# A change to a kernel

A Trainium2 kernel in Tile. Each change is traced through the code before it is run; then its result is given, and at the end why.

## The inputs

From the reference program:

~~~python
D_MODEL = 1024
BATCH = 1
SEQ = 512
DEPTH = 2
POOL_GROUPS = 4
POOL_WINDOWS = (2, 4, 8, 16)
POOL_WIDTH = 3 * D_MODEL // 8
POOL_GROUP_DIM = POOL_WIDTH // POOL_GROUPS
CONV_WIDTH = 3 * D_MODEL // 8
HEAD_DIM = 64
DIL_CONFIGS = ((128, 1), (512, 4), (2048, 16))
HEADS_PER_GROUP = 4
ATTN_HEADS = HEADS_PER_GROUP * len(DIL_CONFIGS)
ATTN_WIDTH = ATTN_HEADS * HEAD_DIM
ATTN_OUT_WIDTH = HEADS_PER_GROUP * HEAD_DIM
ROT_DIM = HEAD_DIM // 4
ROPE_THETA = 500000.0
QUERY_BLOCK = 128
N_BRANCHES = 3
IN_SPLITS = (POOL_WIDTH, CONV_WIDTH, CONV_WIDTH, CONV_WIDTH, ATTN_WIDTH, ATTN_WIDTH, ATTN_WIDTH, N_BRANCHES * D_MODEL)
IN_WIDTH = POOL_WIDTH + 3 * CONV_WIDTH + 3 * ATTN_WIDTH + N_BRANCHES * D_MODEL
MEM_LEN = 256
MEM_HEADS = 4
MEM_HEAD_DIM = D_MODEL // 8
MEM_WIDTH = MEM_HEADS * MEM_HEAD_DIM
D_FF = ((8 * D_MODEL // 3 + 127) // 128) * 128
CONV_K = 3
RMS_EPS = 1e-6
GRID_W = 64
CTX_LEN = 256
ROPE_THETA_2 = 10000.0
NORM_EPS = 1e-6
NEG_INF = -1e30
C_V = 64
def setup_inputs(seed=0):
    out = dict(first_inputs(seed))
    for name, value in second_inputs(seed + 1).items():
        if name != "x":
            out[name + "_2"] = value
    return out
def setup_inputs(seed=0):
    import zlib
    import numpy as np
    out = dict(_drawn_inputs(seed))
    spreads = {}
    factors = {'ada_b_2': 5.683,
     'norm_g_2': 3.206,
     'ab_sink_2': 64.0,
     'diff_lambda_2': 8.0,
     'diff_subln_g_2': 8.0,
     'mla_q_norm_g_2': 8.0,
     'mla_kv_norm_g_2': 7.593}
    for name, (base, spread) in spreads.items():
        noise = np.random.default_rng([zlib.crc32(name.encode()), seed]).standard_normal(out[name].shape)
        drawn = base * np.exp(spread * noise) if base else spread * noise
        out[name] = jnp.asarray(drawn.astype(out[name].dtype))
    for name, factor in factors.items():
        out[name] = (out[name] * factor).astype(out[name].dtype)
    return out
~~~

## The kernel

This version passes the check below. Parts that the changes do not touch are left out, as marked.

~~~python
import math
from contextlib import ExitStack
import numpy as np
import concourse.bass as bass
import concourse.tile as tile
from concourse import mybir
from concourse.masks import make_identity
from concourse._compat import with_exitstack
F32 = mybir.dt.float32
R = mybir.dt.float32r
BF = mybir.dt.bfloat16
BF16 = mybir.dt.np(BF)
# ... lines 13 to 29 left out
class Fill:
    def __init__(self, hold=0.0):
        self.gens, self.owed, self.hold = [], 0.0, hold
    def add(self, key, gen):
        self.gens.append((key, gen))
# ... lines 35 to 40 left out
    def run(self, ns):
        self.owed += ns
        while self.gens and self.owed > 0:
            cost = self._one()
            self.owed -= cost
            if not cost and self.owed < self.hold:
                break
    def need(self, key):
        while any(k == key for k, _ in self.gens):
            self._one()
        self.owed = min(self.owed, 0.0)
    def drain(self):
        while self.gens:
            self._one()
def drain(gen):
    for _ in gen:
        pass
class Net:
    def __init__(self, tc, ctx, I, out):
        self.tc, self.nc, self.I, self.out = tc, tc.nc, I, out
# ... lines 61 to 67 left out
    def pool(self, ctx, name, bufs=1, **kw):
        return ctx.enter_context(self.tc.tile_pool(name=name, bufs=bufs, reuse_waits="tile", **kw))
    def psum_pools(self, ctx, **bufs):
        pool = self.pool(ctx, "psum", space=PSUM)
        self.banks = {tag: (pool, n) for tag, n in bufs.items()}
    def open_ring(self):
        self.ringctx = ExitStack()
        self.psum_pools(self.ringctx, ps=4)
    def psum(self, tag="ps"):
        pool, n = self.banks[tag]
        return pool.tile([P, 2, 512] if tag in ("ps", "S") else [P, 512], F32, name=tag, bufs=n)
    def copy(self, out, in_, scale=1.0):
        return self.nc.scalar.activation(out, in_, AF.Copy, scale=scale)
    def sub(self, out, a, b):
        return self.nc.vector.tensor_tensor(out, a, b, op=ALU.subtract)
    def split(self, hi, lo, src):
        self.copy(hi, src)
        self.sub(lo, src, f32(hi))
    def split_scaled(self, hi, lo, src, s):
        self.copy(hi, src, scale=s)
        self.nc.vector.scalar_tensor_tensor(lo, src, s, f32(hi), op0=ALU.mult, op1=ALU.subtract)
    def wload(self, src, pool=None):
        n = src.shape[1]
        pool = pool or self.wp
        raw = self.rawp.tile([P, 1024], F32, name="raw")
        hi = pool.tile([P, 1024], R, name="whi")
        lo = pool.tile([P, 1024], R, name="wlo")
        self.nc.sync.dma_start(raw[:, :n], src)
        self.split(hi[:, :n], lo[:, :n], raw[:, :n])
        return hi, lo
    def mm3(self, ps, l, r, first, last):
        mm = self.nc.tensor.matmul
        mm(ps, lhsT=l[0], rhs=r[0], start=first, stop=False)
        mm(ps, lhsT=l[0], rhs=r[1], start=False, stop=False)
# ... lines 102 to 108 stand in the diff
        self.nc.sync.dma_start(g, row.partition_broadcast(P))
        return g
    def rstd(self, src, n=D, junk=None):
        nc = self.nc
        s = "" if junk is None else "x"
        if junk is None:
            junk = self.jk.tile([P, D], BF, name="junk")
        ms = self.sm.tile([P, 1], F32, name="ms" + s)
        nc.scalar.activation(junk[:, :n], src, AF.Square, scale=n ** -0.5, accum_out=ms)
        r = self.sm.tile([P, 1], F32, name="rstd" + s)
        nc.gpsimd.tensor_scalar(r, ms, 1.0, EPS, op0=ALU.mult, op1=ALU.add)
        nc.gpsimd.tensor_tensor(r, r, self.mhalf, op=ALU.pow)
        return r
    def at(self, hT, t):
        if len(hT) == 4 and t > 3:
            hT, t = hT[2:], t - 4
        c = slice(t * P, (t + 1) * P)
        return hT[0][..., c], hT[1][..., c]
    def to_T(self, src, hT, t, shift=None, whole=False):
        ps = self.psum("ps" if "ps" in self.banks else "S")
        for kc in range(KC):
            self.nc.tensor.transpose(ps[:, kc // 4, (kc % 4) * P : (kc % 4 + 1) * P], src[:, kc * P : (kc + 1) * P], self.ident)
        hi, lo = self.at(hT, t)
        v = ps.rearrange("p a (k t) -> p (a k) t", k=4)
        if shift is not None:
            for k0 in range(0, KC, 4):
                for kc in range(k0, k0 + 4):
                    self.nc.scalar.activation(hi[:, kc], v[:, kc], AF.Identity, bias=shift[:, kc : kc + 1])
                for kc in range(k0, k0 + 4):
                    self.nc.vector.scalar_tensor_tensor(lo[:, kc], v[:, kc], shift[:, kc : kc + 1], f32(hi[:, kc]), op0=ALU.add, op1=ALU.subtract)
        elif whole:
# ... lines 140 to 143 left out
    def prenorm(self, x, g, hT, t, shift=None, whole=False):
# ... lines 145 to 148 left out
    def postnorm(self, x, y, g, psum=False, last=False):
# ... lines 150 to 152 left out
        if psum and not last:
            stt(yg, y, r, g, op0=ALU.mult, op1=ALU.mult)
            self.nc.gpsimd.tensor_tensor(x, x, yg, op=ALU.add)
            return
        (self.nc.vector if last else self.nc.gpsimd).tensor_tensor(yg, y, g, op=ALU.mult)
        stt(x, yg, r, x, op0=ALU.mult, op1=ALU.add)
# ... lines 159 to 164 left out
        hT = self.new_hT()
        whole = (name, l) == ("norm_mix_pre", 0)
        return hT, lambda t: self.prenorm(self.x[t], g, hT, t, whole=whole)
    def lead2(self, l, i, hT, gp=None):
# ... lines 169 to 187 left out
    def projT(self, ps, unit, hT, kcs, col=0, n=S, w=P, off=0, first=True, last=True):
        for i, kc in enumerate(kcs):
            c = off + i * col
            self.mm3(ps, (unit[0][:, c : c + w], unit[1][:, c : c + w]), (hT[0][:, kc, :n], hT[1][:, kc, :n]),
                     first and i == 0, last and i == len(kcs) - 1)
    def out_part(self, acts, wsrc, tiles, yps, first, last, epi):
        units = [self.wload(w) for w in wsrc]
        def part(t, y):
# ... lines 196 to 198 left out
            else:
                self.nc.vector.tensor_tensor(yps[t], yps[t], y, op=ALU.add)
                if last:
                    epi(t, yps[t])
        self.out_tiles(acts, units, tiles, part)
    def out_tiles(self, acts, units, tiles, epi):
        for t in tiles:
            ps = self.psum()
            for i, (a, u) in enumerate(zip(acts, units)):
# ... lines 208 to 236 left out
    def rope1(self):
        nc, I = self.nc, self.I
# ... lines 239 to 241 left out
        with self.tc.tile_pool(name="ropetmp", bufs=1) as tp:
# ... lines 243 to 258 left out
            for unit in (256.0, 1.0):
                nc.vector.tensor_scalar(n, r, 1.0 / (2 * math.pi * unit), big, op0=ALU.mult, op1=ALU.add)
                nc.vector.tensor_scalar(n, n, big, None, op0=ALU.subtract)
                for q in pieces:
                    nc.vector.scalar_tensor_tensor(r, n, -q * unit, r, op0=ALU.mult, op1=ALU.add)
# ... lines 264 to 267 left out
            nc.vector.tensor_scalar(a, a, -1.0, math.pi / 2, op0=ALU.mult, op1=ALU.add)
            nc.scalar.activation(self.cos2[:, :, 0:8], a, AF.Sin)
            nc.vector.tensor_copy(self.cos2[:, :, 8:16], self.cos2[:, :, 0:8])
            nc.scalar.activation(self.sin2[:, :, 8:16], r, AF.Sin)
            nc.vector.tensor_scalar(self.sin2[:, :, 0:8], self.sin2[:, :, 8:16], -1.0, None, op0=ALU.mult)
    def consts1(self):
        self.poolc = self.c1.tile([P, 3, 2, 17], F32, name="poolc")
        self.nc.sync.dma_start(self.poolc, self.I["poolc"])
    def masks1(self, pool):
        self.mask1 = pool.tile([P, 4, 768], BF, name="mask1")
        self.nc.sync.dma_start(self.mask1, self.I["mask1"])
    def tok_proj(self, hT, wsrc, tiles, n, evac, nk=KC, tags=("p",)):
        ws = [self.wload(wsrc[u]) for u in range((nk + 1) // 2)]
        tiles, todo = list(tiles), []
        for i, t in enumerate(tiles):
            self.ready(t)
            tag = tags[i % len(tags)]
            if i:
                yield 0.0
            ps = (self.psum()[:, 0] if tag == "ps" else self.psum(tag))[:, :n]
            hi, lo = self.at(hT, t)
            for kc in range(nk):
                w, k = ws[kc // 2], kc % 2
                self.mm3(ps, (hi[:, kc], lo[:, kc]),
                         (w[0][:, k * n : k * n + n], w[1][:, k * n : k * n + n]), kc == 0, kc == nk - 1)
                if kc == nk // 2 and t != tiles[-1]:
                    self.ready(tiles[i + 1])
                yield 1.27 * n
            r = evac(t, ps)
            if callable(r):
                todo.append(r)
            if len(todo) > 2:
                todo.pop(0)()
        for r in todo:
# ... lines 302 to 314 stand in the diff
        return pool.tile([P, D], F32, name=name)
    def nmax(self, sv, sink=None, mask=None):
        nm = self.sm.tile([P, 1], F32, name="nm")
        if mask is None:
            self.nc.vector.tensor_reduce(nm, sv, axis=AX.X, op=ALU.min)
        else:
            self.nc.vector.tensor_tensor_reduce(sv, sv, mask, 1.0, FAR, ALU.add, ALU.min, nm)
        if sink is not None:
            self.nc.vector.tensor_tensor(nm, nm, self.nsink[:, sink : sink + 1], op=ALU.min)
        return nm
    def exps(self, sv, nm, n, sink=None):
        nc = self.nc
        Pt = self.ptile()[:, :n]
        den = self.sm.tile([P, 1], F32, name="den")
        nc.scalar.activation(Pt, sv, AF.Exp, bias=nm, scale=-1.0, accum_out=den)
        if sink is not None:
            es = self.sm.tile([P, 1], F32, name="es")
            nc.scalar.activation(es, self.sink[:, sink : sink + 1], AF.Exp, bias=nm)
            nc.vector.tensor_tensor(den, den, es, op=ALU.add)
        nc.vector.reciprocal(den, den)
        return Pt, den
    def norm_probs(self, Pt, r):
        self.nc.gpsimd.tensor_scalar(Pt, Pt, r, 1.0, op0=ALU.mult, op1=ALU.mult)
    def probs_T(self, Pt, nk):
        nc = self.nc
        PT = self.ptp.tile([P, 6, P], F32, name="PT")[:, :nk]
        k0 = 0
        for i, n in enumerate(((nk + 1) // 2, nk // 2)):
            ps = self.psum("T")
            for k in range(n):
                nc.tensor.transpose(ps[:, k * P : (k + 1) * P], Pt[:, (k0 + k) * P : (k0 + k + 1) * P], self.ident)
            src = ps[:, : n * P].rearrange("p (k q) -> p k q", k=n)
# ... lines 347 to 352 left out
    def pv_pair(self, o, PTs, vs):
        nk = PTs[0].shape[1]
        for k in range(nk):
            for h in range(2):
                self.nc.tensor.matmul(o[64 * h : 64 * h + 64], lhsT=vs(h, k), rhs=PTs[h][:, k], start=k == 0, stop=k == nk - 1)
    def proj1(self, l, p, hT, g, tags):
        nc, W = self.nc, self.I["w_qkv"]
        tt = nc.vector.tensor_tensor
        for w, name in enumerate("qk"):
            tok = self.work.tile([P, 4, 384], F32, name="tok")
            yield from self.tok_proj(hT, W[l, p, w], range(4), 384, lambda t, ps: self.copy(tok[:, t], ps), tags=tags)
            U = tok.rearrange("p b (h d) -> p b h d", d=64)
            A = self.work.tile([P, 4, 6, 16], F32, name="ropeA")
            B = self.work.tile([P, 4, 6, 16], F32, name="ropeB")
            for b in range(4):
                cb = self.cos2[:, b].unsqueeze(1).to_broadcast([P, 6, 16])
                tt(A[:, b], U[:, b, :, 0:16], cb, op=ALU.mult)
                tt(B[:, b, :, 0:8], U[:, b, :, 8:16], self.sin2[:, b, 0:8].unsqueeze(1).to_broadcast([P, 6, 8]), op=ALU.mult)
                tt(B[:, b, :, 8:16], U[:, b, :, 0:8], self.sin2[:, b, 8:16].unsqueeze(1).to_broadcast([P, 6, 8]), op=ALU.mult)
                tt(U[:, b, :, 0:16], A[:, b], B[:, b], op=ALU.add)
            s = -(64 ** -0.5) if w == 0 else 1.0
            g[name + "0"] = t0 = self.qk.tile([P, 2, 512], R, name="qk")
            g[name + "12"] = t12 = self.qk.tile([P, 2, 512], F32, name="qk")
            for j in range(3):
                yield 0.0
                ps = self.psum(tags[j % len(tags)])
                for b in range(4):
                    nc.tensor.transpose(ps[:, b * P : (b + 1) * P], tok[:, b, j * P : (j + 1) * P], self.ident)
                    yield 109
                if j == 0:
                    self.split_scaled(t0[:, 0], t0[:, 1], ps, s)
                else:
                    self.copy(t12[:, j - 1], ps, scale=s)
        g["v"] = vt = self.work.tile([P, 4, 384], F32, name="vt", bufs=2)
        yield from self.tok_proj(hT, W[l, p, 2], range(4), 384, lambda t, ps: self.copy(vt[:, t], ps), tags=tags)
    def items1(self, p, g, fill, oT):
        mm = self.nc.tensor.matmul
        sh = {}
        out = []
        def item(b):
            st = {}
            both = [slice(0, 64), slice(64, 128)]
            qs = slice(b * P, (b + 1) * P)
            def qk():
                if b == 0:
                    fill.need(p)
                q0, k0, q12, k12 = g["q0"], g["k0"], g["q12"], g["k12"]
# ... lines 400 to 406 stand in the diff
            def soft():
                st["P"] = []
                for s, nm in zip(st["s"], st["nm"]):
                    Pt, r = self.exps(s, nm, 768)
                    self.norm_probs(Pt, r)
                    st["P"].append(Pt)
            def tr():
                sh[b] = [self.probs_T(Pt, 6) for Pt in st["P"]]
            def pv():
                v = g["v"]
                o = self.psum("p")[:, :P]
                def vs(hh, k):
                    c = hh * 64 + (max(k - 3, 0)) * P
                    return v[:, k if k < 4 else b, c : c + 64]
                self.pv_pair(o, sh[b], vs)
                self.copy(oT[:, qs], o)
            return (qk, soft, tr, pv)
        return [item(b) for b in range(4)]
    def shifts(self, dst, src, k):
        if k in (1, 2):
            return [(dst[:, k:4, :], src[:, 0 : 4 - k, :]), (dst[:, 0:k, 1:], src[:, 4 - k : 4, : P - 1])]
        j = k // 4
        return [(dst[:, :, j:], src[:, :, : P - j])]
    def heads(self, u, k):
        return u[:, 0:k, 0:1] if k in (1, 2) else u[:, :, 0 : k // 4]
    def conv3(self, c, u, w):
        nc = self.nc
        nc.scalar.activation(c, u, AF.Identity, scale=w[:, 2:3])
        for k in (1, 2):
            for d, s in self.shifts(c, u, k):
                nc.vector.scalar_tensor_tensor(d, s, w[:, 2 - k : 3 - k], d, op0=ALU.mult, op1=ALU.add)
    def conv_branch(self, l, hT, bT):
        nc, I = self.nc, self.I
        cw = self.work.tile([P, 3, 3], F32, name="cw")
        nc.sync.dma_start(cw, I["conv_b_w"][l])
        four = lambda ap: ap.rearrange("p (b j) -> p b j", b=4)
        cv = {}
        for c, i in ((0, 0), (0, 1), (1, 0), (1, 1), (0, 2), (2, 0), (2, 1), (1, 2), (2, 2)):
            yield 0.0
            ps = self.psum("p")
            yield from self.projT_steps(ps, self.wload(I["w_conv"][l, 3 * c + i]), hT)
            if i < 2:
                t = self.t2.tile([P, 512], F32, name="t2")
            if i == 0:
                self.copy(t, ps)
                u = t
            elif i == 1:
                nc.vector.tensor_tensor(u, u, ps, op=ALU.mult)
                self.conv3(four(t), four(u), cw[:, c])
                cv[c] = t
            else:
                nc.vector.tensor_tensor(bT[c], cv[c], ps, op=ALU.mult)
    def pool_in(self, l, hT, pooled):
        nc, I = self.nc, self.I
        for c in range(3):
# ... lines 462 to 468 left out
            for i, k in enumerate((1, 2, 4, 8)[: c + 2]):
                nxt = new()
                nc.gpsimd.tensor_copy(self.heads(nxt, k), self.heads(cur, k))
                for (d, s), (d0, _) in zip(self.shifts(nxt, cur, k), self.shifts(cur, cur, k)):
                    nc.gpsimd.tensor_tensor(d, d0, s, op=ALU.add)
# ... lines 474 to 477 left out
            for i, s in enumerate(keep[-2:]):
                nc.vector.tensor_tensor(s[:, :, 0:4], s[:, :, 0:4], pc[:, i, 1:17].rearrange("p (b j) -> p b j", b=4), op=ALU.mult)
            nc.vector.scalar_tensor_tensor(t, keep[-2], pc[:, 0, 0:1], u, op0=ALU.mult, op1=ALU.subtract)
            nc.vector.scalar_tensor_tensor(t, keep[-1], pc[:, 1, 0:1], t, op0=ALU.mult, op1=ALU.add)
            tt = self.qk.tile([P, 2, 512], R, name="qk")
            self.split(tt[:, 0], tt[:, 1], t.rearrange("p b j -> p (b j)"))
            pooled.append(tt)
    def pool_out(self, l, pooled, aT):
        nc, I = self.nc, self.I
# ... lines 487 to 490 left out
        for c in range(3):
            yield 0.0
            ps = self.psum("p")
            for i, (kc, u) in enumerate(blocks[c]):
                s = slice(u * P, (u + 1) * P)
                self.mm3(ps, (wpool[0][:, s], wpool[1][:, s]), (pooled[kc][:, 0], pooled[kc][:, 1]), i == 0, i == len(blocks[c]) - 1)
                yield 648
            nc.scalar.activation(aT[c], ps, AF.Identity, scale=pscale[:, c : c + 1])
    def projT_steps(self, ps, unit, hT):
        for kc in range(KC):
            c = slice(kc * P, (kc + 1) * P)
            self.mm3(ps, (unit[0][:, c], unit[1][:, c]), (hT[0][:, kc], hT[1][:, kc]), kc == 0, kc == KC - 1)
            yield 648
    def mix1(self, l, hT, lead):
        nc, I = self.nc, self.I
        with ExitStack() as ctx:
            cf = ExitStack()
            with ExitStack() as c2:
                if l > 0:
                    self.ringctx.close()
                self.psum_pools(c2, S=2, T=2, p=2)
                if l == 0:
                    self.ready(1)
                    self.rope1()
                    self.consts1()
                    self.ada_setup()
                    with self.tc.tile_pool(name="lambda", bufs=1) as tp:
                        self.lambdas(tp)
                self.t2 = self.pool(c2, "t2", 6)
                self.work = self.pool(c2, "attn")
                self.qk = self.pool(c2, "qk", 6)
                self.ptp = self.pool(c2, "PT", 4)
                fill = Fill(0.0)
                gs = [{}, {}]
                pooled = []
                drain(self.proj1(l, 0, hT, gs[0], ("p", "T", "T")))
                back = self.spill_x(l > 0)
                self.masks1(self.pool(c2, "mask"))
                fp = self.pool(cf, "brf", 8, side="right")
                oF, aF, bF = ([fp.tile([P, 512], F32, name="brf") for _ in range(n)] for n in (2, 3, 3))
                fill.add(1, self.proj1(l, 1, hT, gs[1], ("p",)))
                fill.add("pool", self.pool_in(l, hT, pooled))
                fill.add("conv", self.conv_branch(l, hT, bF))
                fill.add("pool", self.pool_out(l, pooled, aF))
                self.pipeline(self.items1(0, gs[0], fill, oF[0]) + self.items1(1, gs[1], fill, oF[1]), fill, 14400, (0, 0, 1, 2))
                fill.drain()
            self.open_ring()
            mp = self.pool(ctx, "mT", KC)
            with ExitStack() as c2:
                self.t2 = self.pool(c2, "t2", 4)
                bp = self.pool(c2, "br", 8)
                def parts(F):
                    t = bp.tile([P, 2, 512], R, name="br")
                    self.split(t[:, 0], t[:, 1], F)
                    return t
                aT, bT, oT = ([parts(f) for f in F] for F in (aF, bF, oF))
                cf.close()
                self.open_x(back)
                mT = []
                for d in range(KC):
                    w = self.wload(I["w_abc"][l, d])
                    m = None
                    for br in range(3):
                        ps = self.psum()
                        self.projT(ps[:, 0], self.wload(I["w_gate"][l, br * KC + d]), hT, range(KC), col=P)
                        th = self.t2.tile([P, 512], F32, name="t2")
                        nc.scalar.activation(th, ps[:, 0], AF.Tanh, scale=0.5)
                        src = (aT, bT, oT)[br]
                        for i, a in enumerate(src):
                            s = slice(384 * br + i * P, 384 * br + (i + 1) * P)
                            self.mm3(ps[:, 1], (w[0][:, s], w[1][:, s]), (a[:, 0], a[:, 1]), i == 0, i == len(src) - 1)
                        n = self.t2.tile([P, 512], F32, name="t2")
                        nc.vector.scalar_tensor_tensor(n, th, 1.0, ps[:, 1], op0=ALU.add, op1=ALU.mult)
                        if m is not None:
                            nc.gpsimd.tensor_tensor(n, n, m, op=ALU.add)
                        m = n
                    t = mp.tile([P, 2, 512], R, name="mT")
                    self.split_scaled(t[:, 0], t[:, 1], m, 0.5)
                    mT.append((t[:, 0], t[:, 1]))
            self.mem_tiles(l)
            g = self.gain(I["norm_mix_post"][l])
            hT, pre = lead()
            post = lambda t, y: self.postnorm(self.x[t], y, g, psum=True, last=t == 3)
# ... lines 574 to 588 left out
    def mem1(self, l, hT, lead):
        nc, I = self.nc, self.I
        with ExitStack() as ctx:
# ... lines 592 to 616 left out
            qT, oT = (qo.tile([P, 4, 2, 512], R, name=n) for n in ("qT", "oT"))
# ... lines 618 to 640 left out
            def transposes(Ps):
                PT = (mp.tile([P, 8, 256], R, name="PThi"), mp.tile([P, 8, 256], R, name="PTlo"))
                for i, Pt in enumerate(Ps):
# ... lines 644 to 649 left out
            def values(half, PT):
                cs = slice(half * 256, half * 256 + 256)
                for h in range(0, 4, 2):
# ... lines 653 to 657 left out
                    self.split(oT[:, h : h + 2, 0, cs], oT[:, h : h + 2, 1, cs], ps[:, :, :256])
# ... lines 659 to 669 left out
            acts = [(oT[:, h, 0], oT[:, h, 1]) for h in range(4)]
            epi = self.ending(lambda t, y: self.postnorm(self.x[t], y, g, psum=True, last=t > 0), pre, 1)
# ... lines 672 to 679 left out
    def softmax(self, Pt, sv, group, nsink=None):
# ... lines 681 to 688 left out
        if nsink is not None:
# ... lines 690 to 692 left out
            nc.vector.tensor_tensor(den, den, es, op=ALU.add)
# ... lines 694 to 696 left out
    def up_lead(self, load, pss, hT):
        self.ready(1)
        for half in range(2):
            cs = slice(half * 256, half * 256 + 256)
            for f in range(2):
                for i in range(2):
                    self.projT(pss[f][:, i, cs], load[f][i], (hT[0][:, :, cs], hT[1][:, :, cs]), range(KC), col=P, n=256)
                    if f + i:
                        self.ready(1 + f + i)
    def ffn1(self, l, hT, lead):
        nc, I = self.nc, self.I
        last_layer = l == DEPTH - 1
        with ExitStack() as ctx:
# ... lines 710 to 720 left out
            fill = Fill()
            fill.add("ada", self.ada_rows(0, range(3 * l, 3 * l + 3), ap))
            f0 = 0
            early = {}
            for n in (4, 4, 4, 3, 3, 4):
                acts = []
                for f in range(f0, f0 + n):
# ... lines 728 to 754 left out
                    if f > 1:
                        fill.run(1.5)
                epi = None
                if f0 + n == NF:
                    fill.drain()
                    hT, pre = lead()
                    epi = self.ending(lambda t, y: self.postnorm(xs[t], y, g, last=l == 0 or t % 2 > 0), pre, 1)
# ... lines 762 to 773 left out
        nc, I = self.nc, self.I
        raw = self.const.tile([P, KC, 2], F32, name="craw")
# ... lines 776 to 782 left out
    def ada_rows(self, l, parts, pool):
        nc, I = self.nc, self.I
        for i in parts:
            acc = [pool.tile([P, D], F32, name=f"acc{r}") for r in range(2)]
            for kc in range(KC):
                w = pool.tile([P, D], F32, name="adaw", bufs=2)
                nc.sync.dma_start(w, I["ada_w_2"][l][kc * P : (kc + 1) * P, i * D : (i + 1) * D])
                for r in range(2):
# ... lines 791 to 793 left out
                    else:
                        nc.vector.scalar_tensor_tensor(acc[r], w, c, acc[r], op0=ALU.mult, op1=ALU.add)
# ... lines 796 to 811 left out
            nc.vector.tensor_tensor(bias, bias, ps, op=ALU.add)
            if gi is not None:
                nc.vector.scalar_tensor_tensor(bias, bias, 1.0 if i in (1, 4) else 0.0, ng, op0=ALU.add, op1=ALU.mult)
# ... lines 815 to 822 left out
        rows = self.rawp.tile([P, 1024], F32, name="raw")[:KC, :P]
        self.nc.sync.dma_start(rows, self.ada[l][row, i].rearrange("(k p) -> k p", p=P))
        ps = self.psum()[:, 0] if "ps" in self.banks else self.psum("p")
# ... lines 826 to 842 left out
        nc, I = self.nc, self.I
# ... lines 844 to 857 left out
    def rope2(self, U, cos, sin, nh, dim):
# ... lines 859 to 864 left out
        Uv = U.rearrange("p h (a s q) -> p h a s q", a=2, s=2)
        Bv = B.rearrange("p h (a s q) -> p h a s q", a=2, s=2)
        sv = sin.rearrange("p (a s q) -> p a s q", a=2, s=2)
        for s in range(2):
            nc.vector.tensor_tensor(Bv[:, :, :, s], Uv[:, :, :, 1 - s], sv[:, :, s].unsqueeze(1).to_broadcast([P, nh, 2, q]), op=ALU.mult)
        nc.vector.tensor_tensor(U, A, B, op=ALU.add)
    def transposed(self, tok, col, tiles, dst, scale, w=P, tag="p"):
        tiles = list(tiles)
        for i in range(0, len(tiles), 4):
            ts_ = tiles[i : i + 4]
            n = len(ts_) * P
            yield 0.0
            ps = self.psum(tag)
            for j, t in enumerate(ts_):
                self.nc.tensor.transpose(ps[:w, j * P : (j + 1) * P], tok[:, t, col : col + w], self.ident)
                yield 109
            c = slice(ts_[0] * P, ts_[0] * P + n)
            self.split_scaled(dst[:w, 0, c], dst[:w, 1, c], ps[:w, :n], scale)
    def proj_ab(self, hT, i, g, tags, tiles=(0, 1, 2, 3, 4, 5)):
        tok = self.work.tile([P, 6, 256], F32, name="tok")
        v = self.work.tile([P, 6, P], F32, name="v", bufs=3)
        def evac(t, ps):
            self.copy(tok[:, t], ps[:, 0:256])
            self.nc.vector.tensor_copy(v[:, t], ps[:, 256:384])
            if t < 4:
                for u, nh in ((tok, 4), (v, 2))[: 2 if i == 4 else 1]:
                    self.rope2(u[:, t].rearrange("p (h d) -> p h d", d=64), self.tabs["cos_ab"][:, t], self.tabs["sin_ab"][:, t], nh, 64)
        yield from self.tok_proj(hT, self.I["ab_w_in_2"][i], tiles, 384, evac, tags=tags)
        sc = -(64 ** -0.5)
        lst = [("a", tok, 0, sc), ("b", tok, P, 1.0 if i < 4 else sc)] + ([("c", v, 0, 1.0)] if i == 4 else [])
        for n, src, col, s in lst:
            g[n] = self.qk.tile([P, 2, 768], R, name="qk")
            yield from self.transposed(src, col, (4, 5), g[n], s, tag=tags[0])
            yield from self.transposed(src, col, range(4), g[n], s, tag=tags[-1])
        g["v"] = v
    def diff_items(self, h, g, fill, oB):
        nc = self.nc
        out = []
        sh = {}
        def combine(t):
            (p1, r1), (p2, r2) = sh[t]
            self.norm_probs(p1, r1)
            nc.vector.tensor_tensor(r2, r2, self.nlam, op=ALU.mult)
            nc.vector.scalar_tensor_tensor(p1, p2, r2, p1, op0=ALU.mult, op1=ALU.add)
        def finish(t, nk):
            v = g["v"]
            PT = sh["T", t]
            o = self.psum("p")[:, :P]
            for k in range(nk):
                nc.tensor.matmul(o, lhsT=PT[:, k], rhs=v[:, 6 - nk + k], start=k == 0, stop=k == nk - 1)
            r = self.rstd(o, P)
            nc.vector.scalar_tensor_tensor(oB[:, t], o, r, self.subln, op0=ALU.mult, op1=ALU.mult)
        def item(t):
            st = {}
            both = [slice(0, 64), slice(64, 128)]
            q = slice(t * P, (t + 1) * P)
            def qk():
                if t == 0:
                    fill.need(h)
                qT, kT = g["a"], g["b"]
                ql = [(qT[r, 0, q], qT[r, 1, q]) for r in both]
                pss = [self.psum("S") for _ in both]
                for j, c, n in ((0, slice(0, 512), 512), (1, slice(512, 768), 256)):
                    self.mm3_two([ps[:, j, :n] for ps in pss], ql, [(kT[r, 0, c], kT[r, 1, c]) for r in both])
                st["s"] = [ps.rearrange("p a b -> p (a b)")[:, :768] for ps in pss]
                st["nm"] = [self.nmax(s) for s in st["s"]]
            def soft():
                sh[t] = [self.exps(s, nm, 768) for s, nm in zip(st["s"], st["nm"])]
                combine(t)
            def tr():
                sh["T", t] = self.probs_T(sh[t][0][0], 6)
            return (qk, soft, tr, lambda: finish(t, 6), (0, 0, 2, 3))
        def ctx_item(t):
            st = {}
            q = slice(t * P, (t + 1) * P)
            def qk():
                qT, kT = g["a"], g["b"]
                ps = self.psum("S")
                st["nm"] = nm = self.sm.tile([P, 2], F32, name="nm2")
                for m in range(2):
                    rows = slice(64 * m, 64 * m + 64)
                    self.mm3(ps[:, m, :256], (qT[rows, 0, q], qT[rows, 1, q]), (kT[rows, 0, 512:], kT[rows, 1, 512:]), True, True)
                nc.vector.tensor_reduce(nm, ps[:, :, :256], axis=AX.X, op=ALU.min)
                st["s"] = ps
            def soft():
                sh[t] = [self.exps(st["s"][:, m, :256], st["nm"][:, m : m + 1], 256) for m in range(2)]
                combine(t)
            def tr():
                sh["T", t] = self.probs_T(sh[t][0][0], 2)
            return (qk, soft, tr, lambda: finish(t, 2), (0, 0, 2, 3))
        return [item(t) for t in range(4)] + [ctx_item(t) for t in (4, 5)]
    def diff_T(self, oB, oT):
        for t in (4, 5, 0, 1, 2, 3):
            ps = self.psum("p")
            for h in range(4):
                self.nc.tensor.transpose(ps[:, h * P : (h + 1) * P], oB[h][:, t], self.ident)
            hi, lo = self.at(oT, t)
            self.split(hi[:, 4:8], lo[:, 4:8], ps.rearrange("p (h q) -> p h q", h=4))
            yield 436
    def window_items(self, g4, g5, fill, oB, oT):
        sh = {}
        qs = lambda c: (g4["a"], g4["b"], g5["a"], g5["b"])[c]
        def item(t, c, kv):
# ... lines 968 to 989 left out
            def pv():
# ... lines 991 to 994 left out
                hi, lo = self.at(oT, t)
                self.split(hi[:, c], lo[:, c], o)
            return (qk, soft, tr, pv if kv else None)
        def ctx_item(t, half, kv):
# ... lines 999 to 1014 left out
            def pv():
# ... lines 1016 to 1018 left out
                hi, lo = self.at(oT, t)
# ... lines 1020 to 1022 left out
        its = [item(t, c, kv) for t in range(4) for c in range(4) for kv in range(2)]
# ... lines 1024 to 1026 left out
        def begin():
            fill.need(4)
            fill.need(5)
            qk0()
            oT.extend(self.new_hT() + self.new_hC())
        its[0] = (begin,) + its[0][1:]
        k = 8
        t0 = its[k][2]
        def later():
            t0()
            fill.add("oB", self.diff_T(oB, oT))
        its[k] = its[k][:2] + (later,) + its[k][3:]
        return its
    def mix_ab(self, hT, lead):
        nc, I = self.nc, self.I
        with ExitStack() as ctx:
            with ExitStack() as c2:
                self.ringctx.close()
                self.psum_pools(c2, S=2, T=2, p=2)
                self.open_xc()
                hT = hT + self.new_hC()
                rows = []
                def pre(t):
                    if not rows:
                        rows.extend((self.mod_row(0, 1, 1), self.mod_col(0, 1, 0)))
                    self.prenorm(self.xc[t - 4], rows[0], hT, t, rows[1])
                self.late += [(4, lambda: pre(4)), (5, lambda: pre(5))]
                cp = self.pool(c2, "const2")
                self.consts2(cp)
                self.tables(cp, ("cos_ab", "sin_ab"), 64)
                self.work = self.pool(c2, "attn")
                self.qk = self.pool(c2, "qk", 5)
                fill = Fill(1500.0)
                gs = [{} for _ in range(6)]
                drain(self.proj_ab(hT, 0, gs[0], ("p", "T", "T")))
                self.xcctx.close()
                back = self.spill_x()
                self.ptp = self.pool(c2, "PT", 4)
                oBp = self.pool(c2, "oB")
                oB = [oBp.tile([P, 6, P], F32, name=f"oB{h}") for h in range(4)]
                for i in range(1, 6):
                    fill.add(i, self.proj_ab(hT, i, gs[i], ("p",)))
                items = []
                for h in range(4):
                    items += self.diff_items(h, gs[h], fill, oB[h])
                n, oT = len(items), []
                items += self.window_items(gs[4], gs[5], fill, oB, oT)
                self.pipeline(items, fill, ([6000] * 4 + [3000] * 2) * 4 + [200] * (len(items) - n), (0, 1, 4, 5))
                fill.drain()
            self.open_x(back)
            self.open_xc()
            self.open_ring()
            hT = self.b2_out(ctx, 0, oT, I["ab_w_out_2"], self.x + self.xc, lead)
        return hT
    def b2_out(self, ctx, l, oT, W, xs, lead):
        tiles = (4, 5, 0, 1, 2, 3)[6 - len(xs) :]
        gp = self.pool(ctx, "gains", 4 if len(xs) > 4 else 1)
        gc = self.mod_row(l, 1, 2, gp) if len(xs) > 4 else None
        gx = self.mod_row(l, 0, 2, gp)
        hT, pre = lead(oT, gp)
        post = lambda t, y: self.postnorm(xs[t], y, gx if t < 4 else gc, psum=True, last=t == 3)
        self.out_full(ctx, [[o[:, k] for o in oT] for k in range(KC)], W, tiles, self.ending(post, pre, 0))
        return hT
    def ffn2(self, l, hT, xs, parts, nact, lead):
        nc, I = self.nc, self.I
        nt = len(xs)
        tiles = (4, 5, 0, 1, 2, 3)[6 - nt :]
        with ExitStack() as ctx:
            ap = self.pool(ctx, "act", nact)
            sp = self.pool(ctx, "sp", 2)
            self.yp = self.pool(ctx, "y", nt)
            gx = gc = None
            yps = {}
            Wd = I["ffn_w2_2"][l].rearrange("(k p) d -> k p d", p=P)
            W = I["ffn_w13_2"]
            fill, cada = Fill(), ExitStack()
            f0 = 0
            early, earlyc = {}, {}
            hc = hT[2:]
            for n in parts:
                acts = []
                for f in range(f0, f0 + n):
                    if f == 0:
# ... lines 1110 to 1117 left out
                        if l + 1 < DEPTH:
                            backc, back = self.spill_xc(), self.spill_x()
                            fill.add("ada", self.ada_rows(l + 1, range(6), self.pool(cada, "ada", side="right")))
# ... lines 1121 to 1140 left out
                    if f > 1:
                        fill.run(4.2)
                if l + 1 < DEPTH and f0 + n == NF - parts[-1]:
                    fill.drain()
# ... lines 1145 to 1149 left out
                if f0 + n == NF:
# ... lines 1151 to 1153 left out
                    epi = self.ending(lambda t, y: self.postnorm(xs[t], y, gx if t < 4 else gc, last=t > 2), pre, 2 - l)
# ... lines 1155 to 1157 left out
    def mla_latents(self, hT, lat, kTs):
        nc, I = self.nc, self.I
# ... lines 1160 to 1184 left out
        drain(self.tok_proj(hT, I["mla_w_kv_2"], (4, 5, 0, 1, 2, 3), 288, kv_evac, tags=("ps",)))
        drain(self.tok_proj(hT, I["mla_w_q_2"], range(4), 384, lambda t, ps: norm_T(ps, 384, gq, qlT, t), tags=("ps",)))
        ps = self.psum().rearrange("p a b -> p (a b)")
# ... lines 1188 to 1194 left out
    def proj_mla(self, grp, pr, qlT, klT, kT, g, tags):
        nc, I = self.nc, self.I
# ... lines 1197 to 1214 left out
        for i, (c, n) in enumerate(((0, 512), (512, 256))):
# ... lines 1216 to 1229 left out
    def mla_items(self, grp, pr, kT, g, fill, after, oT):
        sh = {}
        def item(t, h):
            st = {}
            q = slice(t * P, (t + 1) * P)
            def qk():
                if (t, h) == (0, 0):
                    fill.need((grp, pr))
                    if after:
                        fill.add(*after)
# ... lines 1240 to 1251 left out
            def pv():
# ... lines 1253 to 1256 left out
                self.split(oT[0][:, 2 * grp + pr, q], oT[1][:, 2 * grp + pr, q], o)
            return (qk, soft, tr, pv if h else None)
        return [item(t, h) for t in range(4) for h in range(2)]
    def mix_mla(self, hT, lead):
        nc, I = self.nc, self.I
        with ExitStack() as ctx:
            with ExitStack() as c2:
# ... lines 1264 to 1271 left out
                oT = self.new_hT()
                self.ringctx.close()
                with ExitStack() as c3:
# ... lines 1275 to 1277 left out
                    fill = Fill(1500.0)
                    gs = [{} for _ in range(4)]
                    keys = [(grp, pr) for grp in range(4) for pr in range(2)]
                    proj = [self.proj_mla(grp, pr, qlT, klT, kTs[pr], gs[grp], ("p",) if grp + pr else ("p", "T", "T")) for grp, pr in keys]
                    drain(proj[0])
                    after = list(zip(keys, proj))[1:] + [None]
                    items = []
                    for (grp, pr), nxt in zip(keys, after):
                        items += self.mla_items(grp, pr, kTs[pr], gs[grp], fill, nxt, oT)
                    self.pipeline(items, fill, 2600, (0, 1, 3, 4))
                    fill.drain()
            self.open_x(back)
            self.open_ring()
            return self.b2_out(ctx, 1, oT, I["mla_w_out_2"][0], self.x, lead)
    def run(self, ctx, stop=None):
# ... lines 1293 to 1305 left out
        hT, pre = self.lead1("norm_mix_pre", 0)
# ... lines 1307 to 1312 left out
        with ExitStack() as c:
            self.c1 = self.pool(c, "const1")
            for l in range(DEPTH):
# ... lines 1316 to 1320 left out
                for n, lead in leads.items():
# ... lines 1322 to 1329 left out
        hT = self.mix_ab(hT, lambda oT, gp: self.lead2(0, 3, oT, gp))
# ... lines 1331 to 1334 left out
        hT = self.ffn2(0, hT, self.x + self.xc, (3, 3, 3, 3, 3, 3, 4), 4, lambda: self.lead2(1, 0, self.new_hT() + self.new_hC()))
# ... lines 1336 to 1339 left out
        hT = self.mix_mla(hT, lambda oT, gp: self.lead2(1, 3, oT))
# ... lines 1341 to 1364 left out
def layout(inp):
# ... lines 1366 to 1382 left out
        ps = []
# ... lines 1384 to 1416 left out
    A["ab_w_out_2"] = w[[0, 4, 1, 5, 2, 6, 3, 7] + list(range(8, 16))].reshape(D, D)
# ... lines 1418 to 1428 left out
    before, after, all_ = nat[None] >= nat[:, None], nat[None] <= nat[:, None], np.ones((P, P), bool)
    ok = np.concatenate([before, all_, after, all_, all_, before, all_, all_, all_], 1)
# ... lines 1431 to 1459 left out
    return {k: np.ascontiguousarray(v) for k, v in A.items()}
def build(nc, arrays, stop=None):
    I = {k: nc.dram_tensor(f"in_{k}_dram", a.shape, mybir.dt.from_np(a.dtype), kind="ExternalInput").ap() for k, a in arrays.items()}
    out = nc.dram_tensor("out_0_dram", (S, D), F32, kind="ExternalOutput").ap()
    with tile.TileContext(nc) as tc, ExitStack() as ctx:
        Net(tc, ctx, I, out).run(ctx, stop)
def kernel(**inputs):
    import concourse.bacc as _bacc
    from concourse.bass_utils import run_bass_kernel_spmd as _run
    arrays = layout({k: np.asarray(v) for k, v in inputs.items()})
    nc = _bacc.Bacc("TRN2", target_bir_lowering=False, num_devices=1)
    build(nc, arrays)
    r = _run(nc, [{f"in_{k}_dram": a for k, a in arrays.items()}], core_ids=[0])
    return r.results[0]["out_0_dram"].reshape(1, S, D)
~~~

## The check

Each version is built for the chip and then run in the instruction-level simulator with its race detector on. The run must end, and the outputs must be finite and agree with the reference within bounds. A version can fail by a data race, a semaphore race, a deadlock, NaN or inf, wrong values, a read of memory that it has not written, or a refusal by the build. The simulator fills memory that was never written with NaN and refuses most reads of bytes that still belong to an earlier tile. Tile gives a tile its slot at its first write; tiles of one tag take their slots in the order in which the code first writes them, while other ready work may be reordered; a deadlock over slots is found when the kernel is built.

## Change 1, to the kernel above

~~~diff
--- before.py
+++ after.py
@@ -102,7 +102,7 @@
         mm(ps, lhsT=l[1], rhs=r[0], start=False, stop=last)
     def mm3_two(self, pss, ls, rs):
         for i, j in ((0, 0), (0, 1), (1, 0)):
-            for ps, l, r in reversed(list(zip(pss, ls, rs))):
+            for ps, l, r in zip(pss, ls, rs):
                 self.nc.tensor.matmul(ps, lhsT=l[i], rhs=r[j], start=(i, j) == (0, 0), stop=i == 1)
     def gain(self, row):
         g = self.gp.tile([P, D], F32, name="g")
@@ -302,13 +302,13 @@
             r()
     def pipeline(self, items, fill, ns, steps=(0, 1, 2, 3)):
         own = [it[4] if len(it) > 4 else steps for it in items]
-        for i in range(max(j + o[3] for j, o in enumerate(own)) + 1):
-            with self.tc.high_priority(offset=3000):
-                for s in (0, 2, 1, 3):
+        with self.tc.manual_schedule(engines={mybir.EngineType.PE}):
+            for i in range(max(j + o[3] for j, o in enumerate(own)) + 1):
+                for s in (3, 0, 2, 1):
                     for j, it in enumerate(items):
                         if j + own[j][s] == i and it[s] is not None:
                             it[s]()
-            fill.run(ns if isinstance(ns, (int, float)) else ns[min(i, len(items) - 1)])
+                fill.run(ns if isinstance(ns, (int, float)) else ns[min(i, len(items) - 1)])
     def ptile(self):
         self.turn = (self.turn + 1) % 6
         pool, name = ((self.big, "big"), (self.gp, "g"), (self.yg, "yg"), (self.big, "big"), (self.gp, "g"), (self.gp, "g"))[self.turn]
@@ -400,7 +400,7 @@
                 pss = [self.psum("S") for _ in both]
                 self.mm3_two([ps[:, 0] for ps in pss], [(q0[r, 0, qs], q0[r, 1, qs]) for r in both], [(k0[r, 0], k0[r, 1]) for r in both])
                 for j in range(2):
-                    for ps, r in reversed(list(zip(pss, both))):
+                    for ps, r in zip(pss, both):
                         mm(ps[:, 1, j * P : (j + 1) * P], lhsT=q12[r, j, qs], rhs=k12[r, j, qs], start=True, stop=True)
                 st["s"] = [ps.rearrange("p a b -> p (a b)")[:, :768] for ps in pss]
                 st["nm"] = [self.nmax(s, mask=self.mask1[:, b]) for s in st["s"]]
~~~

### Trace

1. The hunks, in order.
- `mm3_two`: the inner loop walks `pss` forward instead of reversed; it touches the two "S" PSUM tiles.
- `pipeline`: `high_priority(offset=3000)` goes; `manual_schedule` for PE wraps the whole loop, `fill.run` included; stage order becomes (3, 0, 2, 1) from (0, 2, 1, 3). It touches tags "S", "T", "p", "PT", the `ptile` pools and "qk".
- `items1.qk`: the `q12`/`k12` matmuls walk `pss` forward.

2. Do hunks 1 and 3 alter values? `psum("S")` gives [128, 2, 512] fp32, two banks per tile. Each `ps` still receives (0,0) with start, then (0,1), then (1,0) with stop. Rows 0:64 go to `pss[0]` and rows 64:128 to `pss[1]`, so the two row tiles stay in different banks. In hunk 3 each matmul has `start=True, stop=True` on its own 128 columns of bank 1. The sums are unchanged, and `pss[0]` is now written first, matching its allocation order.

3. Does stage 3 now run before its producer? pv of item j falls at trip j+steps[3] and tr at j+steps[2]. The step tuples are (0,0,1,2), (0,0,2,3), (0,1,4,5) and (0,1,3,4), so tr is always one trip earlier. qk(j) still precedes soft(j), since 0 comes before 1. `pv_pair(o, sh[b], vs)` reads `sh[b]`, shared by the four items of one `items1` call and set once per b. The data order holds.

4. PE order is taken to be code order inside `manual_schedule`, as the name indicates; its definition is not printed. Any PE instruction whose slot is freed only by a later PE instruction then closes a cycle.

5. "PT" in `mix1`: `self.ptp = self.pool(c2, "PT", 4)`, two tiles per item. Trip 1: qk(1), tr(0) takes 2. Trip 2: pv(0) frees 2, then tr(1) takes 2. Trip 9: pv(7) alone. At most 2 are live, fewer than with the old order, where tr came before pv and held 4.

6. "S" has 2 slots. Trip i: qk(i) needs both tiles of item i-1, released by `exps` in soft(i-1), traced in trip i-1. That `exps` needs `ptile` slots. These are freed by the transposes of tr(i-2) at the latest, traced in trip i-1 ahead of soft(i-1) and ahead of qk(i) on PE. Stages 0, 2, 1 keep their old relative order, so this chain points backward. "T" and "p" tiles are evacuated by ScalarE or VectorE directly after their writes.

7. Does the filler exceed its slots? In `mix1`, `self.qk = self.pool(c2, "qk", 6)`. `proj1` allocates `t0` and `t12` for each of q and k, 4 tiles. p=0 is drained first: tiles 1 to 4, read by qk(0) to qk(3), at trips 0 to 3. `fill.add(1, self.proj1(l, 1, ...))` allocates tiles 5 to 8. Tiles 7 and 8 (k of p=1) need slots held by p=0 tiles, whose last reader is qk(3) at trip 3.

8. When does the fill reach them? `fill.run(14400)` runs after each trip. One `tok_proj` yields 4 × 8 × 1.27 × 384 = 15606 ns; the transposes yield 12 × 109 = 1308. The q part totals 16914 and the k `tok_proj` ends at 32520. Budget after trips 0, 1, 2: 14400, 28800, 43200. `_one` is left out. The printed `run` subtracts its cost and breaks on a zero cost only when `owed < hold`, here 0.0, so the loop goes on while `owed > 0`. `fill.need(0)` in qk(0) finds no key 0. With one generator advanced at a time from the front, the k transposes are traced after trip 2, before qk(3).

9. Following those transposes on PE. j=0 writes "p" slot A; its reader `split_scaled(t0[:, 0], ...)` writes tile 7 and needs a "qk" slot. All 6 are live: 1 to 4 until qk(3), 5 and 6 until qk(7). j=1 takes "p" slot B; `self.copy(t12[:, j - 1], ps, scale=s)` writes tile 8, also without a slot. j=2 calls `self.psum(tags[j % len(tags)])` with tags `("p",)` and p=2, so its transposes need slot A or B. Those are released only after the copies, which need qk(3) finished. qk(3) stands behind the j=2 transposes in the fixed PE order. The cycle is closed.

10. Before the change the scheduler could move the prioritised qk(3) ahead of the stalled filler transposes. That freedom is gone on PE.

11. Remaining places. `mix_ab` has "qk" with 5 slots and 2 tiles per `proj_ab`, so the same pattern may recur, later in the program. The `window_items` and `mla_items` bodies are largely left out. No operand or pool size changes, so space and legality stay as they were.

12. Weighing. Hunks 1 and 3 and the stage order close cleanly. The slot cycle of step 9 occurs in the first `pipeline` call, layer 0 of `mix1`, and does not depend on timing once PE order is fixed. It rests on the printed counts plus front-first order in `_one`. The forecast is a deadlock over slots, reported at build.

Verdict before the run: it deadlocks (chance of passing: 17 in 100).

### Result

The version deadlocked.

~~~text
DeadlockException: Deadlock detected!
Tile qk_1200 (needed by I-1207, InstActivation from kernel.py::80) is waiting for a slot of tag 'qk' (without tag= or offset=, a tile's tag is its name) of pool 'qk' (bufs=6); all of that tag's slots are held by qk_412, qk_413, qk_580, qk_581, qk_970, qk_971.
Tile p_1215 (needed by I-1216, InstMatmult from kernel.py::380) is waiting for a slot of tag 'p' (without tag= or offset=, a tile's tag is its name) of pool 'psum' (bufs=2); all of that tag's slots are held by p_1202, p_1209.
Tile whi_1463 (needed by I-1466, InstActivation from kernel.py::80) is waiting for a slot of tag 'whi' (without tag= or offset=, a tile's tag is its name) of pool 'w' (bufs=5); all of that tag's slots are held by whi_1223, whi_1229, whi_1235, whi_1241, whi_1414.
Tile raw_1666 (needed by I-1669, InstDMACopy from kernel.py::95) is waiting for a slot of tag 'raw' (without tag= or offset=, a tile's tag is its name) of pool 'raw' (bufs=3); all of that tag's slots are held by raw_1462, raw_1576, raw_1633.
If the tiles on a line above must be live at the same time, raise bufs= for their tag or give some of them another tag.
  line 1471, in kernel: build(nc, arrays)
  line 1464, in build: with tile.TileContext(nc) as tc, ExitStack() as ctx:
~~~

## Trying a fix

Step 9 of the trace found this cycle. qk_1200 is the `t0` for k of p=1; qk_412, qk_413, qk_580 and qk_581 wait for `qk` of item 3, behind the transposes into p_1215. p_1202 and p_1209 hold both "p" slots. A repair must trace those transposes after `qk` of item 3.

~~~diff
--- before.py
+++ after.py
@@ -533,5 +533,5 @@
                 fill.add("conv", self.conv_branch(l, hT, bF))
                 fill.add("pool", self.pool_out(l, pooled, aF))
-                self.pipeline(self.items1(0, gs[0], fill, oF[0]) + self.items1(1, gs[1], fill, oF[1]), fill, 14400, (0, 0, 1, 2))
+                self.pipeline(self.items1(0, gs[0], fill, oF[0]) + self.items1(1, gs[1], fill, oF[1]), fill, [9600] * 3 + [28800] + [14400] * 4, (0, 0, 1, 2))
                 fill.drain()
             self.open_ring()
~~~

After trip 2 the filler budget is 28800, below 32520, so the k transposes follow item 3's `qk`. By trip 3 the sum is 57600, as before. `pool_out`, near 111642, still comes after item 7's `qk`, which frees the slot of the third pooled tile. In `mix_ab` the counts for "qk" and `v` point backward. No space is added. The left-out `proj_mla` and window bodies may hide another cycle, which is the main risk. Chance of passing: 64 in 100.

The patched version passed the check.

The pass confirms that a change to the filler budget alone is enough to break the cycle; the patched version was not run on a chip. It cures the fault and keeps the PE order over filler, giving up filler work in trips 0 to 2, moved to trip 3. "A repair must trace those transposes after `qk` of item 3" is too strong: eight "qk" slots would also break this cycle, space untested. The forecast's 111642 rests on the left-out body of `pool_in`.

## Why change 1 failed

The rule comes from the code and the message. Under `manual_schedule` PE keeps code order, so a PE instruction must not wait, even through the evacuation of a PSUM tile, on a slot that only a later PE instruction frees.

The original kernel traced the same filler at the same budget. There PE work could be reordered, so qk(3) could pass the filler.

The Trainium skill, "PSUM — Partial Sum Buffer", states that matmuls start and complete in program order.

On a chip. The build stops while the instructions are being ordered, so no program exists and nothing reaches a chip.

The trace in hindsight. Step 9 decided it. The sums of step 8 recount correctly (15606, 16914, 32520, 43200).

Step 11 is false in "2 tiles per `proj_ab`": the call with `i == 4` adds "c" and takes 3. Its doubt about `mix_ab` is settled by the pass, since the patched version leaves that fill as it was and builds.

Step 4 guessed what `manual_schedule` does, and step 8 rested on the left-out `_one`; the results fit both assumptions. Step 6 rested on `ptile` pool sizes that are left out.

To carry over. When a change fixes PE to code order over a loop that interleaves filler work, count the live tiles of each tag at every filler allocation. Check that the PE reader which frees the needed slot is traced before any PE instruction that waits on it, directly or through a PSUM tile's evacuation.
